# A change to a kernel

A Trainium2 kernel in raw Bass. Each change is traced through the code before it is run; then its result is given, and at the end why.

## The inputs

From the reference program:

~~~python
D_MODEL = 1024
BATCH = 1
SEQ = 1024
DEPTH = 2
N_A_LAYERS = DEPTH // 2
N_B_LAYERS = DEPTH - N_A_LAYERS
M_HEADS = 4
M_V_DIM = D_MODEL // M_HEADS
M_QK_DIM = M_V_DIM // 2
M_CHUNK = 128
GATE_CAP = 15.0
M_IN_DIM = 2 * M_HEADS * M_QK_DIM + 2 * D_MODEL + 2 * M_HEADS
A_HEADS = 16
A_KV_HEADS = 4
A_GROUP = A_HEADS // A_KV_HEADS
A_HEAD_DIM = 64
WINDOW = 128
ROPE_DIM = A_HEAD_DIM // 4
ROPE_THETA = 500000.0
D_FF = 4 * D_MODEL
DEEPNORM_ALPHA = (2 * DEPTH) ** 0.25
DEEPNORM_BETA = (8 * DEPTH) ** -0.25
LN_EPS = 1e-5
RMS_EPS = 1e-6
N_MOD = 6
kernel_name = "yoco_mlstm_swa_sink_hybrid"
F32 = jnp.float32
_drawn_inputs = setup_inputs
def setup_inputs(seed: int = 0) -> dict:
    key = jax.random.key(seed)
    ks = jax.random.split(key, 24)
    nrm = jax.random.normal
    D = D_MODEL
    kv_dim = A_KV_HEADS * A_HEAD_DIM
    x = nrm(ks[0], (BATCH, SEQ, D), F32)
    c = nrm(ks[1], (BATCH, D), F32)
    offsets = jax.random.randint(ks[2], (BATCH, 1), 0, 1024, dtype=jnp.int32)
    positions = offsets + jnp.arange(SEQ, dtype=jnp.int32)[None, :]
    ada_w = nrm(ks[3], (DEPTH, D, N_MOD * D), F32) * (0.1 * D ** -0.5)
    ada_b = nrm(ks[4], (DEPTH, N_MOD * D), F32) * 0.01
    kv_ada_w = nrm(ks[5], (D, 2 * D), F32) * (0.1 * D ** -0.5)
    kv_ada_b = nrm(ks[6], (2 * D,), F32) * 0.01
    a_w_in = nrm(ks[7], (N_A_LAYERS, D, M_IN_DIM), F32) * D ** -0.5
    b_i = nrm(ks[8], (N_A_LAYERS, M_HEADS), F32) * 0.01
    b_f = jnp.linspace(3.0, 6.0, M_HEADS, dtype=F32)[None, :] + nrm(ks[9], (N_A_LAYERS, M_HEADS), F32) * 0.01
    a_b_gates = jnp.concatenate([b_i, b_f], axis=-1)
    a_norm_w = 1.0 + 0.02 * nrm(ks[10], (N_A_LAYERS, D), F32)
    a_w_out = nrm(ks[11], (N_A_LAYERS, D, D), F32) * (D ** -0.5 * DEEPNORM_BETA)
    w_k = nrm(ks[12], (D, kv_dim), F32) * D ** -0.5
    w_v = nrm(ks[13], (D, kv_dim), F32) * (D ** -0.5 * DEEPNORM_BETA)
    w_kv = jnp.concatenate([w_k, w_v], axis=-1)
    b_w_q = nrm(ks[14], (N_B_LAYERS, D, A_HEADS * A_HEAD_DIM), F32) * D ** -0.5
    b_sinks = nrm(ks[15], (N_B_LAYERS, A_HEADS), F32) * 0.5
    b_w_o = nrm(ks[16], (N_B_LAYERS, A_HEADS * A_HEAD_DIM, D), F32) * ((A_HEADS * A_HEAD_DIM) ** -0.5 * DEEPNORM_BETA)
    mlp_w_up = nrm(ks[17], (DEPTH, D, D_FF), F32) * D ** -0.5
    mlp_w_down = nrm(ks[18], (DEPTH, D_FF, D), F32) * (D_FF ** -0.5 * DEEPNORM_BETA)
    ln_g = 1.0 + 0.02 * nrm(ks[19], (2 * DEPTH, D), F32)
    ln_b = 0.02 * nrm(ks[20], (2 * DEPTH, D), F32)
    return {"x": x, "c": c, "positions": positions, "ada_w": ada_w, "ada_b": ada_b,
            "kv_ada_w": kv_ada_w, "kv_ada_b": kv_ada_b, "a_w_in": a_w_in, "a_b_gates": a_b_gates,
            "a_norm_w": a_norm_w, "a_w_out": a_w_out, "w_kv": w_kv, "b_w_q": b_w_q,
            "b_sinks": b_sinks, "b_w_o": b_w_o, "mlp_w_up": mlp_w_up, "mlp_w_down": mlp_w_down,
            "ln_g": ln_g, "ln_b": ln_b}
def setup_inputs(seed=0):
    import zlib
    import numpy as np
    out = dict(_drawn_inputs(seed))
    spreads = {}
    factors = {'ada_b': 4.497,
     'kv_ada_w': 4.989,
     'kv_ada_b': 30.505,
     'a_norm_w': 26.567,
     'b_sinks': 38.656}
    for name, (base, spread) in spreads.items():
        noise = np.random.default_rng([zlib.crc32(name.encode()), seed]).standard_normal(out[name].shape)
        drawn = base * np.exp(spread * noise) if base else spread * noise
        out[name] = __import__('jax').numpy.asarray(drawn.astype(out[name].dtype))
    for name, factor in factors.items():
        out[name] = (out[name] * factor).astype(out[name].dtype)
    return out
~~~

## The kernel

This version passes the check below. Parts that the changes do not touch are left out, as marked.

~~~python
import math
from contextlib import ExitStack
import numpy as np
import concourse.bass as bass
from concourse import mybir
F32 = mybir.dt.float32
F32R = mybir.dt.float32r
I32 = mybir.dt.int32
ALU = mybir.AluOpType
ACT = mybir.ActivationFunctionType
P = 128
S = 1024
D = 1024
DFF = 4 * D
T = S // P
K = D // P
HALF = 512
H = 4
DV = D // H
# ... lines 20 to 25 stand in the diff
RH = ROT // 2
THETA = 500000.0
CAP = 15.0
ALPHA = 4.0 ** 0.25
LN_EPS = 1e-5
# ... lines 31 to 37 left out
W_QK, W_V, W_O, W_OUT, W_MLP0 = 0, 8, 16, 24, 32
CHUNKS = DFF // HALF
W_KV = W_MLP0 + 8 * CHUNKS
W_Q = W_KV + 4
W_OP = W_Q + 8
# ... lines 43 to 45 left out
RING = 3
def slot_of(w):
    for first in (W_MLP0, W_MLP1):
        if first <= w < first + 8 * CHUNKS:
            j = (w - first) % 8
            return j % 2 if j < 4 else j - 2
    if w < W_MLP0:
# ... lines 53 to 59 stand in the diff
            j = (w - first) % 8
            if j >= 2 and (w >= first + 8 or j < 4):
                return w - (2 if j < 4 else 8)
            if w >= first + 8:
                return w - 6
    before = [x for x in range(w) if slot_of(x) == slot_of(w)]
# ... lines 66 to 71 left out
UP = [(0, 0), (1, 0), (0, 1), (1, 1), (2, 0), (3, 0), (2, 1), (3, 1)]
def load_order():
# ... lines 74 to 76 left out
    def w(*blocks):
        out.extend(("w", b) for b in blocks)
# ... lines 79 to 92 left out
    ada(G_F0, range(2))
    w(20, 21)
    ada(G_F0, range(2, K)), ada(SH_KV)
    w(22, 23, 24, 25, 26, 27, 28, 29, 30, 31, 32, 33)
    for c in range(CHUNKS):
# ... lines 98 to 104 stand in the diff
ORDER = load_order()
NUMBER = {x: n for n, x in enumerate(ORDER)}
LOADS_MLP0, LOADS_MLP1 = NUMBER["w", W_MLP0 + 4], NUMBER["w", W_MLP1 + 4]
N_LOADS = len(ORDER)
# ... lines 109 to 114 stand in the diff
        nonlocal out
        first[name] = len(out)
        out += what
    add("qk", "A" * 16)
    add("v", "D" * 16)
    add("o0", "A" * 8)
    add("o1a", "A" * 2)
    add("gm0", "A" * 2)
    add("o1b", "A" * 6)
    add("out0", "D" * 8)
    add("out1a", "D" * 4)
    add("gf0", "A" * 2)
    add("out1b", "D" * 4)
    add("mlp0", ("A" * 8 + "D" * 16) * CHUNKS)
# ... lines 129 to 135 stand in the diff
    add("op1b", "D" * 4)
# ... lines 137 to 142 stand in the diff
def early_release(w):
    for n, first in enumerate(PASSES):
        if first <= w < first + 3:
            return 3 * n + w - first + 1
    return None
def groups_through(w):
    for first, name in ((W_MLP0, "mlp0"), (W_MLP1, "mlp1")):
        if first <= w < first + 8 * CHUNKS:
            c, j = divmod(w - first, 8)
# ... lines 152 to 165 stand in the diff
        return where.enter_context(nc.sbuf_tensor(name, shape, dt))
    def sem(name):
        return ctx.enter_context(nc.semaphore(name))
    with ctx:
        resid = sb("resid", [P, T, H * (DV + 1)])
        with ExitStack() as a:
            early_place = sb("early_place", [P, 8 * D], where=a)
            u_whole = sb("u_whole", [P, K, S], where=a)
        uhi = sb("uhi", [P, K, S], F32R)
        ulo = sb("ulo", [P, K, S], F32R)
# ... lines 176 to 179 left out
        acc = sb("acc", [P, D])
# ... lines 181 to 184 left out
        ident = sb("ident", [P, P])
# ... lines 186 to 203 left out
        with ExitStack() as a:
# ... lines 205 to 207 left out
            sinks = sb("sinks", [P, AH], where=a)
            posi = sb("posi", [P, T], I32, where=a)
        small = sb("small", [P, 416])
        with ExitStack() as a:
            dmat = sb("dmat", [P, H, P], where=a)
            ktok = sb("ktok", [P, 2, H, P], where=a)
            with ExitStack() as b:
                gw = sb("gw", [P, K, 8], where=b)
                gws = sb("gws", [P, K, 16], F32R, where=b)
                gt = sb("gt", [P, 4, 2 * HC], where=b)
# ... lines 218 to 224 stand in the diff
            qk = sb("qk", [P, T, D], where=a)
        with ExitStack() as a:
            hhi = sb("hhi", [P, 4, S], F32R, where=a)
            with ExitStack() as b:
                h_whole = sb("h_whole", [P, 4, S], where=b)
            hlo = sb("hlo", [P, 4, S], F32R, where=a)
        with ExitStack() as a:
            kt = sb("kt", [P, 2, S], where=a)
            vv = sb("vv", [P, T, 4 * HD], where=a)
# ... lines 234 to 240 stand in the diff
        X = RING + 1
        rows_dram = nc.dram_tensor("rows_dram", (2, HC, P), F32, kind="Internal").ap()
        resid_dram = nc.dram_tensor("resid_dram", (T, P, D), F32, kind="Internal").ap()
        stage_loaded = [sem("stage_loaded0"), sem("stage_loaded1")]
        early_in = [sem(f"early_in{g}") for g in range(4)]
# ... lines 246 to 250 left out
        group_done = sem("group_done")
        act_evac = sem("act_evac")
        dve_evac = sem("dve_evac")
# ... lines 254 to 291 left out
        ut_ready = sem("ut_ready")
# ... lines 293 to 295 left out
        rows_in = sem("rows_in")
        rows_ready = sem("rows_ready")
        h_written = sem("h_written")
# ... lines 299 to 301 left out
        rope_in = sem("rope_in")
        angle_ready = sem("angle_ready")
        sin_ready = sem("sin_ready")
        att_in = sem("att_in")
        spilled = sem("spilled")
# ... lines 307 to 317 stand in the diff
        p_scaled = sem("p_scaled")
        pv_done = sem("pv_done")
        at_hi = sem("at_hi")
        at_ready = sem("at_ready")
        resid_in = sem("resid_in")
# ... lines 323 to 332 left out
            def mark(self, ins):
                ins.then_inc(self.sem, 1)
                self.n += 1
                self.eng.wait_ge(self.sem, self.n)
        def wait_evac(eng, g, i=0, per=0):
            if g < RING:
                return
            before = g - RING
            count, s = (ACT_BEFORE, act_evac) if ENGINES[before] == "A" else (DVE_BEFORE, dve_evac)
            eng.wait_ge(s, count[before] + 1 + per * i)
# ... lines 343 to 352 left out
        def probs_of(n):
            if n % 4 < 3:
                return probs[:, n % 4]
            return scratch[:].rearrange("p a (g k) -> p (a g) k", k=2 * P)
# ... lines 357 to 360 left out
        def _(sp):
            sp.dma_start(cs[:, 0, :], consts["c"]).then_inc(c_in, 16)
            for g in range(4):
                sp.dma_start(early_blocks(g), early[g]).then_inc(early_in[g], 16)
            for k in range(K):
                sp.dma_start(resid[:, k, 0:S], xt[k]).then_inc(xt_in, 16)
# ... lines 367 to 377 left out
        def _(pool):
# ... lines 379 to 385 left out
            def chunk_rows(w, c, dst, landed):
                src = rows_dram[w].rearrange("(h t) n -> t h n", t=T)[c]
                pool.dma_start(dst, src.partition_broadcast(P)).then_inc(landed, 16)
# ... lines 389 to 409 left out
            for t in range(T):
                pool.dma_start(resid[:, t, 0:D], x[t * P:(t + 1) * P, :]).then_inc(x_in, 16)
            def load_rows(j):
                for r, src in enumerate(("ln_g", "ln_b")):
                    pool.dma_start(lnrows[:, r, :], consts[src][j].partition_broadcast(P)).then_inc(rows_in, 16)
            def scale_rows(j):
                pool.wait_ge(rows_in, 32 * (j + 1))
                pool.tensor_scalar(lnrows[:], lnrows[:], ALPHA, None, ALU.mult).then_inc(rows_ready, 1)
# ... lines 418 to 424 left out
            def spill(t):
                pool.wait_ge(xhat_ready, T + t + 1)
                pool.dma_start(resid_dram[t], resid[:, t, 0:D]).then_inc(spilled, 16)
            pool.wait_ge(hs_ready, H * T)
            pool.dma_start(sinks[:], consts["sinks"].partition_broadcast(P)).then_inc(rope_in, 16)
            pool.dma_start(posi[:], consts["positions"]).then_inc(rope_in, 16)
            pool.dma_start(turns[:, 0, :], consts["inv_freq"].partition_broadcast(P)).then_inc(rope_in, 16)
            pool.wait_ge(gated, 2 * T)
            load_rows(0)
            scale_rows(0)
            for t in range(T):
                norm_scale(0, t)
            for t in range(T):
                norm_scale(1, t)
                if t:
                    spill(t - 1)
# ... lines 441 to 459 stand in the diff
                norm_scale(2, t)
            scale_rows(2)
            pool.wait_ge(h_written, 3 * T)
            load_rows(3)
            for t in range(T):
                norm_scale(3, t)
        @block.scalar
        def _(act):
            for dst, name in ((ident[:], "ident"), (mods[:], "mod_bias"), (fcols[:], "fcols"),
                              (pair_sum[:], "pair_sum"), (gw[:], "gate_w")):
                act.dma_start(dst, consts[name]).then_inc(consts_in, 16)
            act.dma_start(gt[:, 0, :], consts["gate_b"].partition_broadcast(P)).then_inc(consts_in, 16)
            act.wait_ge(c_in, 16)
            act.activation(cs[:, 1, :], cs[:, 0, :], ACT.Exp, scale=-1.0).then_inc(gate_e, 1)
            act.wait_ge(consts_in, 96)
            act.activation(gws[:, :, 0:8], gw[:], ACT.Copy).then_inc(gate_e, 1)
            def split(n, w, i=0, per=0):
# ... lines 477 to 481 left out
                if former is not None:
                    if early_release(former):
                        act.wait_ge(released, early_release(former))
                    else:
                        act.wait_ge(group_done, groups_through(former) + 24 * i)
                act.activation(whi[:, slot_of(w), :], stage[:, n % 2, :], ACT.Copy).then_inc(hi_ready, 1)
            def splits(*blocks):
                for w in blocks:
                    split(NUMBER["w", w], w)
            def first_u(half):
                cut = slice(half * HALF, (half + 1) * HALF)
                for k in range(K):
                    act.wait_ge(u_made, K * half + k + 1)
                    act.activation(uhi[:, k, cut], resid[:, k, cut], ACT.Copy).then_inc(u_hi, 1)
# ... lines 496 to 499 left out
            def evac_qk(n):
                for half in range(2):
                    g = FIRST["qk"] + 2 * n + half
                    act.wait_ge(group_done, g + 1)
                    act.activation(qk[:, 4 * half:4 * half + 4, n * P:(n + 1) * P],
                                   ps[:, g % RING, :].rearrange("p (c t) -> p c t", c=4), ACT.Copy,
                                   scale=1.0 if n < H else 1.0 / math.sqrt(P)).then_inc(act_evac, 1)
# ... lines 507 to 509 left out
            act.activation(scratch[0:16], ps[0:16, X:X + 2, :], ACT.Copy).then_inc(gate_e, 1)
            evac_qk(1)
            act.wait_ge(gate_v, 3)
            act.activation(gt[:, 2, :], gt[:, 1, :], ACT.Tanh, scale=1.0 / CAP).then_inc(gate_e, 1)
# ... lines 514 to 533 left out
            def decays(c):
                act.wait_ge(negm_in, 16 * (c + 1))
                for h in range(H):
                    last = act.activation(dmat[:, h, :], dmat[:, h, :], ACT.Exp,
                                          bias=cols[:, 0, h * T + c:h * T + c + 1])
# ... lines 539 to 580 left out
            def make_u(event, t, mul, add):
                cut = slice(t * P, (t + 1) * P)
                act.wait_ge(tr_done, 2 * (event + t) + 1)
                for k in range(4):
                    last = act.activation(u_whole[:, k, cut], ps[:, X + 2 * (t % 2), k * P:(k + 1) * P],
                                          ACT.Identity, scale=mul[:, k:k + 1],
                                          bias=0.0 if add is None else add[:, k:k + 1])
# ... lines 588 to 597 left out
            def make_xhat(ln, t):
                act.wait_ge(ln_ready, T * ln + t + 1)
                act.activation(resid[:, t, 0:D], resid[:, t, 0:D], ACT.Identity,
                               scale=rstd[:, t % 2, :], bias=nmr[:, t % 2, :]).then_inc(xhat_ready, 1)
# ... lines 602 to 625 left out
            def mlp_up(first, w0, load0, h0, i=0, per=0):
                for u in range(8):
                    f, half = UP[u]
                    cut = slice(half * HALF, (half + 1) * HALF)
                    act.wait_ge(group_done, first + u + 1 + 24 * i)
                    act.activation(h_whole[:, f, cut], ps[:, (first + u) % RING, :], ACT.Relu).then_inc(act_evac, 1)
                    act.wait_ge(relu_sq, h0 + u + 1 + 8 * i)
                    act.activation(hhi[:, f, cut], h_whole[:, f, cut], ACT.Copy).then_inc(h_hi, 1)
# ... lines 634 to 651 left out
            def evac_kt(t):
                act.wait_ge(kt_done, t + 1)
                act.activation(kt[:, :, t * P:(t + 1) * P],
                               ps[:, M, 0:2 * P].rearrange("p (m n) -> p m n", m=2), ACT.Copy).then_inc(kt_evac, 1)
            for t in range(T):
                if t == 3:
                    make_gate_row(FIRST["gm1"])
                if t >= 1:
                    if t == T - 2:
                        splits(102, 103)
                    evac_kt(t - 1)
# ... lines 663 to 711 stand in the diff
                    make_gate_row(FIRST["gf1"])
                if t == 4:
                    splits(116, 117)
                if t >= LAG:
                    make_u(TR_LN2, t - LAG, mulv[:, 4, :], addv[:, 4, :])
# ... lines 717 to 724 left out
        def _(v):
# ... lines 726 to 746 left out
            def take_mod(vec, i=0):
                v.wait_ge(sum_done, vec + 1 + i)
                dst = mods[:, vec + i, :]
                v.tensor_tensor(dst, ps[:, M, 0:K], dst, ALU.add).then_inc(sum_read, 1)
            def scale(n, w, i=0, per=0):
                if is_scaled(w):
                    loaded(v, n, i, per)
                    src = stage[:, n % 2, :]
                    gate = gate_row[:, 0:D]
                    if W_OUT <= w < W_MLP0 or W_OP <= w < W_MLP1:
                        nh = (w - W_OUT if w < W_MLP0 else w - W_OP) // 4
                        src = src.rearrange("p (k n) -> p k n", k=2)
                        gate = gate[:, nh * HALF:(nh + 1) * HALF].unsqueeze(1).to_broadcast([P, 2, HALF])
                    v.tensor_tensor(src, src, gate, ALU.mult).then_inc(scaled, 1)
            def low(n, w, i=0, per=0):
                v.wait_ge(hi_ready, WEIGHTS_BEFORE[n] + 1 + 8 * i)
                v.tensor_tensor(wlo[:, slot_of(w), :], stage[:, n % 2, :], fr(whi[:, slot_of(w), :]),
                                ALU.subtract).then_inc(loads_used, 1)
            def preps(*blocks):
                for w in blocks:
                    scale(NUMBER["w", w], w)
                    low(NUMBER["w", w], w)
# ... lines 769 to 777 left out
            def first_u(half):
                cut = slice(half * HALF, (half + 1) * HALF)
# ... lines 780 to 1047 left out
            def affine(ln, t):
                v.wait_ge(rows_ready, ln + 1)
                step.mark(v.tensor_tensor(resid[:, t, 0:D], resid[:, t, 0:D], lnrows[:, 0, :], ALU.mult))
                v.tensor_tensor(resid[:, t, 0:D], resid[:, t, 0:D], lnrows[:, 1, :], ALU.add).then_inc(h_written, 1)
# ... lines 1052 to 1054 left out
            def mlp_chunk(first, w0, load0, h0, i=0, per=0, with_ada=False, tail=None, residual=None):
# ... lines 1056 to 1071 left out
                for d in range(16):
                    t, nh = d // 2, d % 2
# ... lines 1074 to 1079 left out
                    dst = resid[:, t, nh * HALF:(nh + 1) * HALF]
# ... lines 1081 to 1115 left out
            def rotate(src, dst, heads, t):
                def table(a, n):
                    return rope[:, t, a:a + n].unsqueeze(1).to_broadcast([P, heads, n])
                part = rtmp[:, :, 0:heads, :]
                step.mark(v.tensor_copy(dst, src))
                v.tensor_tensor(part[:, 1, :, 0:RH], src[:, :, RH:ROT], table(ROT, RH), ALU.mult)
                step.mark(v.tensor_tensor(part[:, 1, :, RH:ROT], src[:, :, 0:RH], table(ROT + RH, RH), ALU.mult))
                ins = v.tensor_tensor(part[:, 0], src[:, :, 0:ROT], table(0, ROT), ALU.mult)
                ins.then_inc(dve_evac, 1)
            def finish_rotation(dst, heads):
                part = rtmp[:, :, 0:heads, :]
                v.tensor_tensor(dst[:, :, 0:ROT], part[:, 0], part[:, 1], ALU.add).then_inc(roped, 1)
            for t in range(T):
# ... lines 1129 to 1133 left out
                v.wait_ge(group_done, g + 1)
                src = ps[:, g % RING, :].rearrange("p (h d) -> p h d", d=HD)
                if t >= 2:
                    v.wait_ge(kt_done, t - 1)
                dst = probs[:, t % 2, 0, :].rearrange("p (h d) -> p h d", d=HD)
                step.mark(v.tensor_copy(vv[:, t, :], ps[:, g % RING, 4 * HD:8 * HD]))
                rotate(src[:, 0:4], dst, 4, t)
                v.wait_ge(dve_evac, DVE_BEFORE[g] + 1)
                finish_rotation(dst, 4)
                if t >= 1:
                    take_u(TR_Q, t - 1, mulv[:, 3, :], addv[:, 3, :])
                if t >= 2:
                    make_lo(TR_Q, t - 2)
            take_u(TR_Q, T - 1, mulv[:, 3, :], addv[:, 3, :])
            make_lo(TR_Q, T - 2)
            make_lo(TR_Q, T - 1)
# ... lines 1150 to 1217 stand in the diff
                add_out(g, t, 1, 1.0)
                v.wait_ge(dve_evac, DVE_BEFORE[g] + 1)
                norm(2, t)
                if t == 4:
                    gate_row_made("gf1")
                    preps(116, 117)
# ... lines 1224 to 1234 left out
            def final(t):
# ... lines 1236 to 1238 left out
                v.tensor_tensor(tile, tile, lnrows[:, 1, :], ALU.add).then_inc(final_ready, 1)
# ... lines 1240 to 1243 left out
            v.wait_ge(rows_in, 128)
# ... lines 1245 to 1248 left out
        def _(pe):
# ... lines 1250 to 1253 left out
            def need(w):
                pe.wait_ge(loads_used, NUMBER["w", w] + 1)
            def sum_vector(vec, i=0, load=None, per=0):
# ... lines 1257 to 1259 left out
                else:
                    pe.wait_ge(loads_used, (NUMBER["ada", vec, K - 1] if load is None else load) + 1 + per * i)
# ... lines 1262 to 1267 left out
            def build_row(g, n):
                pe.wait_ge(diag_ready, n)
                for half in range(2):
                    wait_evac(pe, g + half)
# ... lines 1272 to 1276 left out
            def by_token(g, w0, t, part=(0, 1, 2, 3)):
                for j in part:
                    w = w0 + j
                    if t == 0:
                        need(w)
                    if j == 0:
                        wait_evac(pe, g)
                    s = slot_of(w)
                    for kk in range(2):
                        k = 2 * j + kk
                        cut, col = slice(t * P, (t + 1) * P), slice(kk * HALF, (kk + 1) * HALF)
                        last = product(ps[:, g % RING, :], uhi[:, k, cut], ulo[:, k, cut], whi[:, s, col],
                                       wlo[:, s, col], start=(j == 0 and kk == 0), stop=(j == 3 and kk == 1))
                    if t == T - 1 and j < 3:
                        last.then_inc(released, 1)
                if part[-1] == 3:
                    last.then_inc(group_done, 1)
# ... lines 1294 to 1474 left out
            def mlp_chunk(first, w0, load0, h0, i=0, per=0, with_ada=False, tail=None, head=None):
                for u in range(8):
                    f, half = UP[u]
# ... lines 1478 to 1482 left out
                    cut = slice(half * HALF, (half + 1) * HALF)
# ... lines 1484 to 1487 left out
                    last.then_inc(group_done, 1)
# ... lines 1489 to 1491 left out
                for d in range(16):
                    t, nh = d // 2, d % 2
# ... lines 1494 to 1496 left out
                    wait_evac(pe, g, i, 16 if ENGINES[g - RING] == "D" else 8)
                    cut, col = slice(t * P, (t + 1) * P), slice(nh * HALF, (nh + 1) * HALF)
# ... lines 1499 to 1501 left out
                    last.then_inc(group_done, 1)
# ... lines 1503 to 1513 left out
            def k_transposed(t):
                pe.wait_ge(roped, t + 1)
                if t:
                    pe.wait_ge(kt_evac, t)
                else:
                    pe.wait_ge(sum_read, NVEC)
                for m in range(2):
                    last = pe.transpose(ps[:, M, m * P:(m + 1) * P], probs[:, t % 2, 0, m * P:(m + 1) * P], ident[:])
                last.then_inc(kt_done, 1)
            def q_input(t):
                pe.wait_ge(xhat_ready, T + t + 1)
                transpose_tile(TR_Q, t, resid[:, t, :])
            for t in range(T):
                if t < T - 2:
                    pe.wait_ge(ut_ready, 2 * (TR_KV + t) + 2)
                    by_token(kv_group(t), W_KV, t)
                elif t == T - 2:
                    pe.wait_ge(ut_ready, 2 * (TR_KV + T))
                    last_two(kv_group(t), W_KV)
                if t == 0:
                    normed(TR_KV, 1, T - 1)
                if t == 2:
                    build_row(FIRST["gm1"], 3)
# ... lines 1537 to 1613 stand in the diff
                mlp_chunk(FIRST["mlp1"], W_MLP1, LOADS_MLP1, 8 * CHUNKS, i, 8)
            mlp_chunk(FIRST["mlp1"] + 24 * end, W_MLP1 + 8 * end, LOADS_MLP1 + 8 * end, 8 * CHUNKS + 8 * end)
def arrange(inputs):
    f = {k: np.asarray(a) for k, a in inputs.items()}
    ada = [f["ada_w"][0].reshape(K, P, 6, D), f["kv_ada_w"].reshape(K, P, 2, D), f["ada_w"][1].reshape(K, P, 6, D)]
    bias = [f["ada_b"][0].reshape(6, D), f["kv_ada_b"].reshape(2, D), f["ada_b"][1].reshape(6, D)]
    where = [(0, 1), (0, 0), (0, 2), (0, 3), (0, 4), (0, 5), (1, 0), (1, 1), (2, 0), (2, 1), (2, 2), (2, 3), (2, 4),
# ... lines 1621 to 1675 left out
~~~

## The check

Each version is built for the chip and then run in the instruction-level simulator with its race detector on. The run must end, and the outputs must be finite and agree with the reference within bounds. A version can fail by a data race, a semaphore race, a deadlock, NaN or inf, wrong values, a read of memory that it has not written, or a refusal by the build. The simulator fills memory that was never written with NaN and refuses most reads of bytes that still belong to an earlier tile. The race detector takes semaphore waits and drains, with what follows from them, as order. Queue order serves between TensorE's matmuls and transposes, except in the row-tile case below; on another engine it does not order a compute instruction's write after an earlier compute instruction's read, whatever the distance. It also counts as data races, when nothing orders them, two engines on one PSUM bank and 32-partition quadrant, reads included; two matmuls from different row tiles of one tiling mode into one bank and quadrant; and two Pool instructions in which different Q7 cores both read or both write the same 16 partitions, the cores being counted from each operand's start partition. A wait on an engine's compute instruction covers its earlier compute instructions. Most reads of SBUF or PSUM bytes last written under another tensor's name are refused, padding included.

## Change 1, to the kernel above

~~~diff
--- before.py
+++ after.py
@@ -20,6 +20,7 @@
 HC = H * T
 AH = 16
 UNITS = AH // 4 * T
+PAIRS = UNITS // 2
 HD = 64
 GROUP = 4
 ROT = HD // 4
@@ -53,7 +54,7 @@
         return (w - W_MLP0) % SLOTS
     if w < W_OP:
         return (w - W_KV) % SLOTS
-    return [0, 1, 2, 3, 2, 3, 4, 5][w - W_OP]
+    return [0, 1, 2, 3, 4, 5, 2, 3][w - W_OP]
 def former_in_slot(w):
     for first in (W_MLP0, W_MLP1):
         if first <= w < first + 8 * CHUNKS:
@@ -98,7 +99,7 @@
         w(*[W_MLP0 + 8 * c + j for j in CHUNK_LOADS])
         if c < CHUNKS - 1:
             ada(SC_KV + c)
-    w(98, 99, 100, 101, 102, 103, 104, 105, 106, 107, 108, 109, 110, 111, 114, 115, 112, 113, 116, 117)
+    w(98, 99, 100, 101, 102, 103, 104, 105, 106, 107, 108, 109, 110, 111, 112, 113, 114, 115, 116, 117)
     for c in range(CHUNKS):
         w(*[W_MLP1 + 8 * c + j for j in CHUNK_LOADS if W_MLP1 + 8 * c + j < N_W])
     return out
@@ -109,6 +110,14 @@
 WEIGHTS_BEFORE = [sum(x[0] == "w" for x in ORDER[:n]) for n in range(N_LOADS + 1)]
 SCALED_BEFORE = [sum(x[0] == "w" and is_scaled(x[1]) for x in ORDER[:n]) for n in range(N_LOADS + 1)]
 assert sorted(x[1] for x in ORDER if x[0] == "w") == list(range(N_W))
+def query_groups():
+    out = [("q", 0, 0)]
+    for t in range(1, T):
+        out += [("q", 0, t), ("t", 0, t - 1)]
+    for t in range(T):
+        out += [("q", 1, t), ("t", 1, t - 1) if t else ("t", 0, T - 1)]
+    return out + [("t", 1, T - 1)]
+QUERY = query_groups()
 def group_engines():
     out, first = "", {}
     def add(name, what):
@@ -129,7 +138,7 @@
     add("kva", "D" * 3)
     add("gm1", "A" * 2)
     add("kvb", "D" * 5)
-    add("q", "D" * 16)
+    add("q", "".join("D" if kind == "q" else "A" for kind, _, _ in QUERY))
     add("op0", "D" * 8)
     add("op1a", "D" * 4)
     add("gf1", "A" * 2)
@@ -137,6 +146,7 @@
     add("mlp1", ("A" * 8 + "D" * 16) * CHUNKS)
     return out, first
 ENGINES, FIRST = group_engines()
+QUERY_GROUP = {x: FIRST["q"] + n for n, x in enumerate(QUERY)}
 ACT_BEFORE = [ENGINES[:g].count("A") for g in range(len(ENGINES) + 1)]
 DVE_BEFORE = [ENGINES[:g].count("D") for g in range(len(ENGINES) + 1)]
 PASSES = [W_V, W_V + 4, W_O, W_O + 4, W_OUT, W_OUT + 4, W_KV, W_Q, W_Q + 4, W_OP, W_OP + 4]
@@ -152,14 +162,17 @@
             return FIRST[name] + 24 * c + (UP.index((j, 1)) + 1 if j < 4 else 24)
     if w < W_V:
         return FIRST["qk"] + 2 * w + 2
-    for first, names in ((W_OP, ("op0", "op1b")), (W_Q, ("q", "q")), (W_KV, ("kvb", "kvb")), (W_OUT, ("out0", "out1b")),
+    if W_Q <= w < W_OP:
+        return QUERY_GROUP["q", (w - W_Q) // 4, T - 1] + 1
+    for first, names in ((W_OP, ("op0", "op1b")), (W_KV, ("kvb", "kvb")), (W_OUT, ("out0", "out1b")),
                          (W_O, ("o0", "o1b")), (W_V, ("v", "v"))):
         if w >= first:
             second = (w - first) // 4
-            size = {"q": T * (1 + second), "v": T * (1 + second), "kvb": 5, "o1b": 6, "out1b": 4, "op1b": 4}
+            size = {"v": T * (1 + second), "kvb": 5, "o1b": 6, "out1b": 4, "op1b": 4}
             return FIRST[names[second]] + size.get(names[second], T)
 TR_HS, TR_LN0, TR_KV, TR_Q, TR_LN2 = (T * i for i in range(5))
 LAG = 2
+LATE = {1: (108,), 2: (109,), 7: (110, 111), 9: (112,), 10: (113,)}
 def build(nc, stream, early, xt, x, consts, out):
     ctx = ExitStack()
     def sb(name, shape, dt=F32, where=ctx):
@@ -218,7 +231,7 @@
             decay_rows = sb("decay_rows", [P, H * P], where=a)
         m_prev_col = gt[0:HC, 3, 0:1]
         with ExitStack() as a:
-            probst = sb("probst", [P, 2, 2, HALF], where=a)
+            probst = sb("probst", [P, 2, HALF], where=a)
         lnrows = sb("lnrows", [P, 2, D])
         sb("pad", [P, 8])
         with ExitStack() as a:
@@ -234,7 +247,7 @@
             probs = sb("probs", [P, 3, GROUP, 2 * P], where=a)
             mask = sb("mask", [P, 2 * P], where=a)
             rtmp = sb("rtmp", [P, 2, 8, ROT], where=a)
-            att = sb("att", [P, 4, 6, GROUP], where=a)
+            att = sb("att", [P, 2, 6, 2 * GROUP], where=a)
         aux = sb("aux", [P, 8 * D])
         ps = ctx.enter_context(nc.psum_tensor("ps", [P, 8, HALF], F32))
         M = RING
@@ -307,11 +320,10 @@
         roped = sem("roped")
         kt_done = sem("kt_done")
         kt_evac = sem("kt_evac")
-        side_t = sem("side_t")
-        q_taken = sem("q_taken")
         p_t = sem("p_t")
         p_taken = sem("p_taken")
         scores = sem("scores")
+        half_read = sem("half_read")
         max_ready = sem("max_ready")
         exp_ready = sem("exp_ready")
         den_ready = sem("den_ready")
@@ -441,19 +453,30 @@
             spill(T - 1)
             pool.wait_ge(group_done, FIRST["kva"])
             pool.dma_start(mask[:], consts["mask"]).then_inc(att_in, 16)
-            for n in range(UNITS):
-                lo = P if n < 4 else 0
+            pool.wait_ge(group_done, FIRST["gm1"] + 2)
+            pool.wait_ge(h_written, T)
+            for dst, src in ((lnrows[:, 1, :], "ln_g"), (acc[:], "ln_b")):
+                pool.dma_start(dst, consts[src][1].partition_broadcast(P)).then_inc(rows_in, 16)
+            pool.wait_ge(rows_in, 64)
+            pool.tensor_scalar(lnrows[:, 1, :], lnrows[:, 1, :], ALPHA, None, ALU.mult)
+            pool.tensor_scalar(acc[:], acc[:], ALPHA, None, ALU.mult).then_inc(rows_ready, 1)
+            def scale_probs(n):
+                p, r = n // 2, n % 2
+                lo = P if p % T == 0 else 0
                 pool.wait_ge(den_ready, n + 1)
                 pool.tensor_tensor(probs_of(n)[:, :, lo:], probs_of(n)[:, :, lo:],
-                                   att[:, n % 4, 5, :].unsqueeze(2).to_broadcast([P, GROUP, 2 * P - lo]),
+                                   att[:, p % 2, 5, 4 * r:4 * r + 4].unsqueeze(2).to_broadcast([P, GROUP, 2 * P - lo]),
                                    ALU.mult).then_inc(p_scaled, 1)
-                if n % 4 == 0:
-                    t = n // 4
-                    pool.wait_ge(side_t, 2 * t + 2)
+            for p in range(PAIRS):
+                for r in range(2):
+                    scale_probs(2 * p + r)
+                t = p + 1 - T
+                if 0 <= t < T:
+                    pool.wait_ge(scores, 2 * (T + t) + 2)
+                    if t:
+                        pool.wait_ge(resid_in, 16 * t)
                     pool.dma_start(resid[:, t, 0:D], resid_dram[t]).then_inc(resid_in, 16)
             pool.wait_ge(pv_done, UNITS)
-            load_rows(1)
-            scale_rows(1)
             pool.wait_ge(h_written, 2 * T)
             load_rows(2)
             for t in range(T):
@@ -663,49 +686,56 @@
                     make_u(TR_Q, t - 1, mulv[:, 3, :], addv[:, 3, :])
             evac_kt(T - 1)
             make_u(TR_Q, T - 1, mulv[:, 3, :], addv[:, 3, :])
-            splits(104, 105, 106, 107, 108, 109)
-            def take_q(pair):
-                m = pair % 2
-                act.wait_ge(side_t, pair + 1)
-                if pair >= 2:
-                    act.wait_ge(scores, pair - 1)
-                act.activation(acc[:, m * HALF:(m + 1) * HALF], ps[:, X + 3, :], ACT.Copy,
-                               scale=1.0 / math.sqrt(HD)).then_inc(q_taken, 1)
+            splits(104, 105)
+            def take_q(nh, t):
+                g = QUERY_GROUP["t", nh, t]
+                act.wait_ge(group_done, g + 1)
+                act.activation(resid[:, t, nh * HALF:(nh + 1) * HALF], ps[:, g % RING, :], ACT.Copy,
+                               scale=1.0 / math.sqrt(HD)).then_inc(act_evac, 1)
             def exps(n):
-                lo, small, p = P if n < 4 else 0, att[:, n % 4], probs_of(n)
-                act.wait_ge(max_ready, n + 1)
+                p, r = n // 2, n % 2
+                lo, small, dst = P if p % T == 0 else 0, att[:, p % 2], probs_of(n)
+                act.wait_ge(max_ready, p + 1)
                 for g in range(GROUP):
-                    act.activation(p[:, g, lo:], p[:, g, lo:], ACT.Exp,
-                                   bias=small[:, 1, g:g + 1], accum_out=small[:, 2, g:g + 1])
-                act.activation(small[:, 4, :], small[:, 3, :], ACT.Exp).then_inc(exp_ready, 1)
+                    k = GROUP * r + g
+                    last = act.activation(dst[:, g, lo:], dst[:, g, lo:], ACT.Exp,
+                                          bias=small[:, 1, k:k + 1], accum_out=small[:, 2, k:k + 1])
+                if r == 0:
+                    last = act.activation(small[:, 4, :], small[:, 3, :], ACT.Exp)
+                last.then_inc(exp_ready, 1)
             def take_pt(n):
                 act.wait_ge(p_t, n + 1)
-                if n >= 2:
-                    act.wait_ge(pv_done, n - 1)
-                for j in range(1 if n < 4 else 0, 2):
-                    last = act.activation(probst[:, n % 2, j, :], ps[:, X + j, :], ACT.Copy)
+                if n:
+                    act.wait_ge(pv_done, n)
+                for j in range(1 if n // 2 % T == 0 else 0, 2):
+                    last = act.activation(probst[:, j, :], ps[:, X + 1 + j, :], ACT.Copy)
                 last.then_inc(p_taken, 1)
-            def out_hi(pair):
-                b, m = pair // 2, pair % 2
-                act.wait_ge(pv_done, 2 * pair + 2)
+            def out_hi(p):
+                m, b = p // T, p % T
+                act.wait_ge(pv_done, 2 * p + 2)
+                if m == 0:
+                    act.wait_ge(group_done, QUERY_GROUP["q", 1, b] + 1)
                 act.activation(uhi[:, 4 * m:4 * m + 4, b * P:(b + 1) * P],
-                               ps[:, X + 2, :].rearrange("p (k n) -> p k n", k=4), ACT.Copy).then_inc(at_hi, 1)
-            take_q(0)
-            take_q(1)
+                               ps[:, X + 3, :].rearrange("p (k n) -> p k n", k=4), ACT.Copy).then_inc(at_hi, 1)
+            for t in range(T - 2):
+                take_q(0, t)
+            splits(106)
             exps(0)
+            take_q(0, T - 2)
+            splits(107)
             exps(1)
-            for n in range(UNITS):
-                if n + 2 < UNITS:
-                    exps(n + 2)
-                take_pt(n)
-                if n < 4:
-                    splits((110, 111, 114, 115)[n])
-                if n % 2 == 0 and n // 2 + 2 < UNITS // 2:
-                    take_q(n // 2 + 2)
-                if n % 2 == 0 and n:
-                    out_hi(n // 2 - 1)
-            out_hi(UNITS // 2 - 1)
-            splits(112, 113)
+            for p in range(PAIRS):
+                take_pt(2 * p)
+                if p + 1 < PAIRS:
+                    exps(2 * p + 2)
+                take_pt(2 * p + 1)
+                if p + 1 < PAIRS:
+                    exps(2 * p + 3)
+                out_hi(p)
+                if p <= T:
+                    take_q(*((1, p - 1) if p else (0, T - 1)))
+                splits(*LATE.get(p, ()))
+            splits(114, 115)
             for t in range(T):
                 make_xhat(2, t)
                 if t == 3:
@@ -1150,68 +1180,86 @@
             gate_row_made("gm1")
             preps(104, 105)
             v.wait_ge(spilled, 16 * T)
-            for nh in range(2):
-                for t in range(T):
-                    g = FIRST["q"] + T * nh + t
-                    if t == T - 1 and nh == 0:
-                        preps(106, 107)
-                    v.wait_ge(group_done, g + 1)
-                    v.wait_ge(roped, T + T * nh + t)
-                    dst = resid[:, t, nh * HALF:(nh + 1) * HALF].rearrange("p (h d) -> p h d", d=HD)
-                    rotate(ps[:, g % RING, :].rearrange("p (h d) -> p h d", d=HD), dst, 8, t)
-                    v.wait_ge(dve_evac, DVE_BEFORE[g] + 1)
-                    finish_rotation(dst, 8)
-                if nh == 0:
-                    preps(108, 109)
-            def maxima(n):
-                lo, u = (P if n < 4 else 0), n % 4
-                small = att[:, n % 4]
-                v.wait_ge(scores, n // 2 + 1)
-                if n >= 4:
-                    v.wait_ge(p_t, n - 3)
-                for g in range(GROUP):
-                    bank, at = 2 * (n % 2) + g // 2, g % 2 * 2 * P
-                    last = v.tensor_tensor_reduce(probs_of(n)[:, g, lo:], ps[:, bank, at + lo:at + 2 * P],
-                                                  mask[:, lo:], 1.0, sinks[:, 4 * u + g:4 * u + g + 1],
-                                                  ALU.add, ALU.max, small[:, 0, g:g + 1])
-                step.mark(last)
-                step.mark(v.tensor_scalar(small[:, 1, :], small[:, 0, :], -1.0, None, ALU.mult))
-                v.tensor_tensor(small[:, 3, :], small[:, 1, :], sinks[:, 4 * u:4 * u + 4],
-                                ALU.add).then_inc(max_ready, 1)
+            def rotate_q(nh, t):
+                g = QUERY_GROUP["q", nh, t]
+                v.wait_ge(group_done, g + 1)
+                v.wait_ge(roped, T + T * nh + t)
+                dst = resid[:, t, nh * HALF:(nh + 1) * HALF].rearrange("p (h d) -> p h d", d=HD)
+                rotate(ps[:, g % RING, :].rearrange("p (h d) -> p h d", d=HD), dst, 8, t)
+                v.wait_ge(dve_evac, DVE_BEFORE[g] + 1)
+                finish_rotation(dst, 8)
+            def maxima(p, half):
+                m, lo, small = p // T, (P if p % T == 0 else 0), att[:, p % 2]
+                v.wait_ge(scores, 2 * p + half + 1)
+                if p >= 2:
+                    v.wait_ge(p_t, 2 * p - 2)
+                for r in range(2):
+                    for gg in range(2):
+                        g = 2 * half + gg
+                        k, head = GROUP * r + g, GROUP * (2 * m + r) + g
+                        last = v.tensor_tensor_reduce(probs_of(2 * p + r)[:, g, lo:],
+                                                      ps[:, M + r, gg * 2 * P + lo:(gg + 1) * 2 * P],
+                                                      mask[:, lo:], 1.0, sinks[:, head:head + 1],
+                                                      ALU.add, ALU.max, small[:, 0, k:k + 1])
+                last.then_inc(half_read, 1)
+                if half:
+                    v.wait_ge(half_read, 2 * p + 2)
+                    step.mark(v.tensor_scalar(small[:, 1, :], small[:, 0, :], -1.0, None, ALU.mult))
+                    v.tensor_tensor(small[:, 3, :], small[:, 1, :], sinks[:, 8 * m:8 * m + 8],
+                                    ALU.add).then_inc(max_ready, 1)
             def totals(n):
-                small = att[:, n % 4]
+                p, cut = n // 2, slice(n % 2 * GROUP, (n % 2 + 1) * GROUP)
+                small = att[:, p % 2]
                 v.wait_ge(exp_ready, n + 1)
-                step.mark(v.tensor_tensor(small[:, 5, :], small[:, 2, :], small[:, 4, :], ALU.add))
-                v.reciprocal(small[:, 5, :], small[:, 5, :]).then_inc(den_ready, 1)
-            def out_lo(pair):
-                b, m = pair // 2, pair % 2
+                step.mark(v.tensor_tensor(small[:, 5, cut], small[:, 2, cut], small[:, 4, cut], ALU.add))
+                v.reciprocal(small[:, 5, cut], small[:, 5, cut]).then_inc(den_ready, 1)
+            def out_lo(p):
+                m, b = p // T, p % T
                 cut = slice(b * P, (b + 1) * P)
-                v.wait_ge(at_hi, pair + 1)
-                v.tensor_tensor(ulo[:, 4 * m:4 * m + 4, cut], ps[:, X + 2, :].rearrange("p (k n) -> p k n", k=4),
+                v.wait_ge(at_hi, p + 1)
+                v.tensor_tensor(ulo[:, 4 * m:4 * m + 4, cut], ps[:, X + 3, :].rearrange("p (k n) -> p k n", k=4),
                                 fr(uhi[:, 4 * m:4 * m + 4, cut]), ALU.subtract).then_inc(at_ready, 1)
-            v.wait_ge(att_in, 16)
-            maxima(0)
-            maxima(1)
-            totals(0)
-            maxima(2)
-            totals(1)
-            for n in range(UNITS):
-                if n + 3 < UNITS:
-                    maxima(n + 3)
-                if n + 2 < UNITS:
-                    totals(n + 2)
-                if n < 4:
-                    preps((110, 111, 114, 115)[n])
-                if n % 2 == 0 and n:
-                    out_lo(n // 2 - 1)
-            out_lo(UNITS // 2 - 1)
-            v.wait_ge(resid_in, 16 * T)
-            for t in range(T):
-                if t == T - 1:
-                    preps(112, 113)
-                affine(1, t)
+            def affine_kv(t):
+                v.wait_ge(resid_in, 16 * (t + 1))
+                v.wait_ge(rows_ready, 2)
+                step.mark(v.tensor_tensor(resid[:, t, 0:D], resid[:, t, 0:D], lnrows[:, 1, :], ALU.mult))
+                v.tensor_tensor(resid[:, t, 0:D], resid[:, t, 0:D], acc[:], ALU.add).then_inc(h_written, 1)
+            def add_first(t):
                 v.wait_ge(h_written, T + t + 1)
                 add_out(FIRST["op0"] + t, t, 0, 1.0)
+            for t in range(T - 2):
+                rotate_q(0, t)
+            v.wait_ge(att_in, 16)
+            maxima(0, 0)
+            rotate_q(0, T - 2)
+            maxima(0, 1)
+            preps(106)
+            rotate_q(0, T - 1)
+            totals(0)
+            preps(107)
+            totals(1)
+            for p in range(PAIRS):
+                more = p + 1 < PAIRS
+                if more:
+                    maxima(p + 1, 0)
+                    maxima(p + 1, 1)
+                if 1 <= p <= T:
+                    rotate_q(1, p - 1)
+                if p >= T + 2:
+                    add_first(p - T - 2)
+                for w in LATE.get(p - 1, ()):
+                    low(NUMBER["w", w], w)
+                for w in LATE.get(p, ()):
+                    scale(NUMBER["w", w], w)
+                if p >= T:
+                    affine_kv(p - T)
+                if more:
+                    totals(2 * p + 2)
+                    totals(2 * p + 3)
+                out_lo(p)
+            add_first(T - 2)
+            preps(114, 115)
+            add_first(T - 1)
             diagonal(G_F1)
             for t in range(T):
                 g = half_group("op1", t)
@@ -1537,77 +1585,87 @@
                 if t >= 1:
                     k_transposed(t - 1)
                     q_input(t - 1)
-            for nh in range(2):
-                for t in range(T):
-                    pe.wait_ge(ut_ready, 2 * (TR_Q + t) + 2)
-                    g = FIRST["q"] + T * nh + t
-                    by_token(g, W_Q + 4 * nh, t)
-                    if nh == 0 and t == 0:
-                        k_transposed(T - 1)
-                        q_input(T - 1)
-            def turn_q(pair):
-                if pair:
-                    pe.wait_ge(q_taken, pair)
+            def query(nh, t, part=(0, 1, 2, 3)):
+                pe.wait_ge(ut_ready, 2 * (TR_Q + t) + 2)
+                by_token(QUERY_GROUP["q", nh, t], W_Q + 4 * nh, t, part)
+            def turn_q(nh, t):
+                g = QUERY_GROUP["t", nh, t]
+                pe.wait_ge(roped, T + T * nh + t + 1)
+                wait_evac(pe, g)
                 for j in range(4):
-                    last = pe.transpose(ps[:, X + 3, j * P:(j + 1) * P],
-                                        resid[:, pair // 2, (4 * (pair % 2) + j) * P:(4 * (pair % 2) + j + 1) * P],
-                                        ident[:])
-                last.then_inc(side_t, 1)
-            def make_scores(pair):
-                b, m = pair // 2, pair % 2
+                    last = pe.transpose(ps[:, g % RING, j * P:(j + 1) * P],
+                                        resid[:, t, (4 * nh + j) * P:(4 * nh + j + 1) * P], ident[:])
+                last.then_inc(group_done, 1)
+            def make_scores(p, half):
+                m, b = p // T, p % T
                 lo = P if b == 0 else 0
-                pe.wait_ge(q_taken, pair + 1)
-                if pair:
-                    pe.wait_ge(max_ready, 2 * pair)
-                for g in range(GROUP):
+                pe.wait_ge(act_evac, ACT_BEFORE[QUERY_GROUP["t", m, b]] + 1)
+                if 2 * p + half:
+                    pe.wait_ge(half_read, 2 * p + half)
+                for gg in range(2):
+                    g = 2 * half + gg
                     for r in range(2):
-                        part = slice(r * HD, (r + 1) * HD)
-                        bank, at = 2 * r + g // 2, g % 2 * 2 * P
-                        last = pe.matmul(ps[:, bank, at + lo:at + 2 * P],
-                                         acc[part, (4 * m + g) * P:(4 * m + g + 1) * P],
+                        part, at = slice(r * HD, (r + 1) * HD), gg * 2 * P
+                        last = pe.matmul(ps[:, M + r, at + lo:at + 2 * P],
+                                         resid[part, b, (4 * m + g) * P:(4 * m + g + 1) * P],
                                          kt[part, m, (b - 1) * P + lo:(b + 1) * P], start=True, stop=True)
                 last.then_inc(scores, 1)
             def turn_p(n):
                 pe.wait_ge(p_scaled, n + 1)
                 if n:
                     pe.wait_ge(p_taken, n)
-                for j in range(1 if n < 4 else 0, 2):
+                for j in range(1 if n // 2 % T == 0 else 0, 2):
                     for g in range(GROUP):
-                        last = pe.transpose(ps[:, X + j, g * P:(g + 1) * P],
+                        last = pe.transpose(ps[:, X + 1 + j, g * P:(g + 1) * P],
                                             probs_of(n)[:, g, j * P:(j + 1) * P], ident[:])
                 last.then_inc(p_t, 1)
             def make_pv(n):
-                b, u = n // 4, n % 4
+                p, half = n // 2, n % 2
+                m, b = p // T, p % T
                 pe.wait_ge(p_taken, n + 1)
-                if n % 2 == 0 and n:
-                    pe.wait_ge(at_ready, n // 2)
-                first, at = (1 if b == 0 else 0), n % 2 * 2 * P
+                if half == 0 and p:
+                    pe.wait_ge(at_ready, p)
+                u, first, at = 2 * m + half, (1 if b == 0 else 0), half * 2 * P
                 for j in range(first, 2):
-                    turned = probst[:, n % 2, j, :].rearrange("p (a r q) -> p a r q", a=2, r=2)
+                    turned = probst[:, j, :].rearrange("p (a r q) -> p a r q", a=2, r=2)
                     for r in range(2):
-                        last = pe.matmul(ps[r * HD:(r + 1) * HD, X + 2, at:at + 2 * P],
+                        last = pe.matmul(ps[r * HD:(r + 1) * HD, X + 3, at:at + 2 * P],
                                          vv[:, b - 1 + j, u * HD:(u + 1) * HD], turned[:, :, r, :],
                                          start=(j == first), stop=(j == 1))
                 last.then_inc(pv_done, 1)
-            pe.wait_ge(roped, 3 * T)
-            pe.wait_ge(kt_evac, T)
-            pe.wait_ge(ut_ready, 2 * (TR_Q + T))
-            turn_q(0)
-            make_scores(0)
-            turn_q(1)
-            make_scores(1)
-            for n in range(UNITS + 1):
-                if n % 2 == 1 and (n + 3) // 2 < UNITS // 2:
-                    make_scores((n + 3) // 2)
-                if n < UNITS:
-                    turn_p(n)
-                if n % 2 == 0 and n // 2 + 2 < UNITS // 2:
-                    turn_q(n // 2 + 2)
-                if n:
-                    make_pv(n - 1)
-            pe.wait_ge(at_ready, 2 * T)
-            for t in range(T):
-                by_token(FIRST["op0"] + t, W_OP, t)
+            def beside(p, part):
+                if p < T:
+                    query(1, p, part)
+                elif p > T:
+                    pe.wait_ge(at_ready, p)
+                    by_token(FIRST["op0"] + p - T - 1, W_OP, p - T - 1, part)
+            query(0, 0)
+            k_transposed(T - 1)
+            q_input(T - 1)
+            for t in range(1, T):
+                query(0, t)
+                turn_q(0, t - 1)
+                if t == T - 3:
+                    pe.wait_ge(kt_evac, T)
+                    make_scores(0, 0)
+                if t == T - 2:
+                    make_scores(0, 1)
+            for p in range(PAIRS):
+                if p + 1 < PAIRS:
+                    make_scores(p + 1, 0)
+                beside(p, (0,))
+                turn_p(2 * p)
+                if p + 1 < PAIRS:
+                    make_scores(p + 1, 1)
+                beside(p, (1,))
+                make_pv(2 * p)
+                turn_p(2 * p + 1)
+                beside(p, (2, 3))
+                make_pv(2 * p + 1)
+                if p <= T:
+                    turn_q(*((1, p - 1) if p else (0, T - 1)))
+            pe.wait_ge(at_ready, PAIRS)
+            by_token(FIRST["op0"] + T - 1, W_OP, T - 1)
             second_half("op1", "gf1", 4, W_OP + 4, 2, TR_LN2)
             mlp_chunk(FIRST["mlp1"], W_MLP1, LOADS_MLP1, 8 * CHUNKS, head=lambda t: normed(TR_LN2, 2, t))
             with pe.Fori(1, end) as i:
~~~

### Trace

1. Hunks, in order.
 - Constants: PAIRS = 16. W_OP slots become [0,1,2,3,4,5,2,3], with loads in order 108..117.
 - `QUERY` is 32 ring groups: 16 "q" (evacuated by DVE) and 16 "t" (by Act). `groups_through` follows it.
 - `LATE` places the splits of 108..113.
 - `probst` halves to [P,2,HALF]; `att` goes from [4,6,4] to [2,6,8]. Semaphores `side_t` and `q_taken` go, `half_read` comes.
 - Pool: ln row 1 goes into `lnrows[:, 1, :]` and `acc` early; `scale_probs`; `resid` is reloaded per t from p = 7.
 - Act: `take_q` into `resid`, `exps`, `take_pt`, `out_hi` by pair.
 - DVE: `rotate_q`, `maxima` in halves, `affine_kv`, `add_first`.
 - PE: `turn_q` in ring banks, scores in banks M, X, turned probabilities in X+1, X+2, PV in X+3; `beside` interleaves query half 1 and op0.

2. Group order. QUERY indices are q(0,t)=2t-1 (q(0,0)=0), t(0,t)=2t+2 for t<7, q(1,t)=15+2t, t(0,7)=16, t(1,t)=18+2t for t<7, t(1,7)=31. PE emits query(0,0), then query(0,t), turn_q(0,t-1); then at p=0 query(1,0), turn_q(0,7); at p=1 query(1,1), turn_q(1,0); at p=8 turn_q(1,7). This is the same order, so `group_done` counts agree. Act takes t-groups and DVE q-groups in the same order, so `ACT_BEFORE` and `DVE_BEFORE` agree. op0 starts at p=9.

3. PSUM banks: RING 3 gives ring 0..2, M=3, X=4. Scores use `M + r` (3, 4), turned probabilities 5 and 6, PV 7. Row tiles r=0 and r=1 go to different banks, so two row tiles never meet in one. Could `make_scores(0, 0)` at t=5 hit bank 4 while Act or DVE still empties TR_Q transposes, since query(0,5)'s `ut_ready` wait is for its own tile only? It also waits for take_q(0,0)'s `act_evac`, and take_q stands after `make_u(TR_Q, T - 1, ...)` on Act. turn_q waited on `roped`, which DVE raises after the last `take_u`. Both sides are covered, and bank 3 by `kt_evac` T. Banks 6 and 7 are freed before turn_p by query(0,7)'s wait on `ut_ready`.

4. Scores handshake. make_scores(p,half) waits for `half_read` 2p+half; maxima(p,half) waits for `scores` 2p+half+1 and raises `half_read` to 2p+half+1. First: scores(0,1) needs 1. Middle: scores(8,0) needs 16, reached by maxima(7,1). Last: scores(15,1) needs 31. No overwrite of an unread half.

5. att and probs reuse. Pair p waits `p_t` 2p-2, so units up to 2p-3 are turned, which is all of pair p-2, owner of the same att half and probs slots. Being turned implies scaled by Pool, hence att read. att[:, p%2] holds k=4r+g; the sink is head 8m+4r+g, and `sinks[:, 8 * m:8 * m + 8]` matches. `small[:, 4, :]` is computed for all eight at r=0, before totals of either half. Before `small[:, 0, :]` is read there is `v.wait_ge(half_read, 2 * p + 2)`. At p=0, `probs[:, 1, 0]` was k's staging, but k_transposed(7) precedes the scores that maxima waits for.

6. Single `probst`. take_pt(n) waits pv_done n, make_pv(n) waits p_taken n+1, turn_p(n) waits p_taken n. Bank 7: make_pv(2p) waits at_ready p, and out_lo follows out_hi through at_hi. Closed.

7. lnrows against probst. `probst` leaves its stack before `lnrows` is placed, so they overlap. The new probst is 2·512·4 = 4 KiB and covers only `lnrows[:, 0, :]`; the early DMA writes `lnrows[:, 1, :]` only. The DMA waits `h_written` T, so affine(0) has finished reading. load_rows(2) waits pv_done UNITS and h_written 2T. rows_in: 32 then 64, later scale_rows(2) wants 96; rows_ready: 2, then 3. Counts agree.

8. acc. Its writers besides this are left out. Pool waits group_done gm1+2 before filling it; affine_kv reads it under rows_ready 2. Does diagonal(G_F1), which may write acc, follow the last read? add_first(7) waits h_written 2T, covering affine_kv(7). The body of add_out, called between affine_kv calls, is left out; nothing printed shows it touching acc or scratch.

9. resid reuse. rotate_q(0,t) follows `spilled` 16T and query(0,t). turn_q waits roped T+T·nh+t+1; take_q overwrites after group_done; scores read after act_evac. rotate_q(1,b) writes columns 512.. while scores of m=0 read 0..511. Pool reloads tile t at p=7+t after scores 2(8+t)+2, which is both halves of pair 8+t, the last readers. At t=0 that is 18; at t=7, 32. It waits resid_in 16t before each next DMA, so no partial counts mix, as the Trainium skill's DMA page warns they can. affine_kv(t) at p=8+t waits 16(t+1).

10. uhi and ulo. out_hi(b) for m=0 overwrites block b, still read by query(1,b), but waits `QUERY_GROUP["q", 1, b] + 1`. beside(p) with t=p-9 reads pairs t and 8+t under at_ready p, that is pairs 0..p-1. For p=9 pairs 0 and 8 are included.

11. Weights. Formers: 108←102 (released 24), 109←103 (group q(0,7)), 110←104 (25), 111←105 (26), 112←106 (27), 113←107 (q(1,7)), 114←110 (30), 115←111 (op0 end). Act splits 110 at p=7 while PE runs query(1,7) at p=7, whose j=0 raises released 25. DVE lows: 108 at p=2, 109 at 3, 110/111 at 8, 112 at 10, 113 at 11. Load 112 needs stage space freed by low 110. In p=10 low(112) precedes scale(113). Load, scale, split and low orders all agree. need(110) at PE p=9 is met by DVE p=8. The final preps(114,115) wait for op0's last group, which waits on evacuation of op0+4 (add_first(4), p=14), not on add_first(7).

12. Deadlock by one pair. DVE p: maxima(p+1,·) needs make_scores at PE p, which needs turn_p(2p), fed by totals at DVE p-1. totals(2p+3) needs exps(2p+3), after take_pt(2p+1), after turn_p(2p+1), after make_pv(2p), after out_lo(p-1). out_lo(p) follows out_hi(p). At p=10 add_first(0) waits op0+0, done at PE p=9. PE p=12's op0+3 waits add_first(0). The prologue: split 106 needs released 22 from query(0,7), whose ring wait is on take_q(0,4), already issued; scores(0,1) before it needs only maxima(0,0). exps(1) precedes totals(1). No cycle.

13. Same-engine order on DVE: rotate_q waits the previous `roped` before reusing rtmp, and each read-after-write uses `step.mark` or a semaphore. Operands stay legal: Pool touches only SBUF, transposes keep fp32 data, and att and probst do not grow.

14. No fault follows from the printed lines. The riskiest new access is Pool's early fill of `lnrows[:, 1, :]` and `acc`; it closes on `pool.wait_ge(h_written, T)`, the halved probst, and add_first's h_written wait. What remains is add_out's unseen body. The forecast is that the change passes.

Verdict before the run: it passes the check (chance of passing: 82 in 100).

### Result

The version passed the check. It also gave the right result on a Trainium2 chip.

## Why change 1 passed

A near version failed with a semaphore race:

~~~text
SemaphoreRace: DVE (I-4586) waits for semaphore $182 resid_in >= 16, which can be met by Pool (I-346) (incremented it to 16) and also by Pool (I-352) (incremented it to 32): on hardware the wait may pass after either.
~~~

From that version to this one:

~~~diff
--- before.py
+++ after.py
@@ -474,4 +474,6 @@
                 if 0 <= t < T:
                     pool.wait_ge(scores, 2 * (T + t) + 2)
+                    if t:
+                        pool.wait_ge(resid_in, 16 * t)
                     pool.dma_start(resid[:, t, 0:D], resid_dram[t]).then_inc(resid_in, 16)
             pool.wait_ge(pv_done, UNITS)
~~~

The easiest place to break is the per-tile reload of `resid` by Pool. All eight DMAs raise one semaphore, `resid_in`, by 16, and `affine_kv(t)` waits for the intermediate value `v.wait_ge(resid_in, 16 * (t + 1))`. The replaced code waited only once, for `16 * T`, so there no increment was left over that could stand in for another.

In the near version nothing held DMA t+1 back until DMA t had landed. The scores wait orders only the readers of the old tile. The message names the result: a wait for 16 that the DMA taking it to 16, or the one taking it to 32, can meet. These are likely the reloads of tiles 0 and 1, and the waiter `affine_kv(0)`.

The Trainium skill's DMA page gives the rule: with two DMAs in flight on one semaphore, early engine completions of the later one can fill the count, so the tile can be read stale. The added lines `if t:` and `pool.wait_ge(resid_in, 16 * t)` leave one DMA in flight, so each value has one source. The early rows need no such step: their two DMAs are awaited together by `pool.wait_ge(rows_in, 64)`. This version passed the simulator and gave the right result on the chip.

The trace in hindsight. The forecast was right. Step 9 decided it: it quoted the wait on 16t before each next DMA and tied it to partial counts mixing.

One rests on lines that are not printed: step 11 says "Formers: 108←102 (released 24), 109←103 (group q(0,7))". `slot_of` gives 108 slot 0 and 109 slot 1 in the [0,1,2,3,4,5,2,3] table, and its rule for blocks 98 to 107 is only partly printed, so these two formers rest on left-out lines; the printed `LATE` entries, 108 at p=1 and 109 at p=2, do fit. The releases themselves recount: 102 gives 24, 104 gives 25.

Step 8's doubt about `add_out` touching `acc` is settled for the simulator by the pass.

To carry over. When one final wait on a DMA semaphore is split into per-tile waits on intermediate counts, check that each DMA is issued only after the earlier one's full count has been awaited, or give each DMA in flight its own semaphore.
